# A change to a kernel

A Trainium2 kernel in Tile. Each change is traced through the code before it is run; then its result is given, and at the end why.

## The inputs

From the reference program:

~~~python
D_MODEL = 1024
BATCH = 1
SEQ = 512
DEPTH = 1
CHUNK = 64
D_PLE = 256
D_FF = 2816
D_CONV = 512
CONV_WIDTH = 31
N_HEADS_GLA = 4
D_GLA_K = 256
D_GLA_V = 512
HEAD_K = D_GLA_K // N_HEADS_GLA
HEAD_V = D_GLA_V // N_HEADS_GLA
GATE_RANK = 16
GATE_TAU = 16.0
D_MIX = D_CONV + D_GLA_V
D_IN = 2 * D_CONV + 2 * D_GLA_K + 2 * D_GLA_V + GATE_RANK
EPS = 1e-6
SPLIT_POINTS = (
    D_CONV,
    2 * D_CONV,
    2 * D_CONV + D_GLA_K,
    2 * D_CONV + 2 * D_GLA_K,
    2 * D_CONV + 2 * D_GLA_K + D_GLA_V,
    2 * D_CONV + 2 * D_GLA_K + 2 * D_GLA_V,
)
kernel_name = "hymba_conformer_gla_macaron_block"
_drawn_inputs = setup_inputs
def setup_inputs(seed: int = 0) -> dict:
    key = jax.random.key(seed)
    ks = jax.random.split(key, 24)
    f32 = jnp.float32
    def w(k, shape, fan_in):
        return jax.random.normal(k, shape, f32) * (fan_in ** -0.5)
    def gain(k, shape):
        return 1.0 + 0.05 * jax.random.normal(k, shape, f32)
    def bias(k, shape, scale=0.02):
        return scale * jax.random.normal(k, shape, f32)
    return {
        "x": jax.random.normal(ks[0], (BATCH, SEQ, D_MODEL), f32),
        "p": jax.random.normal(ks[1], (DEPTH, BATCH, SEQ, D_PLE), f32),
        "ffn1_norm": gain(ks[2], (DEPTH, D_MODEL)),
        "ffn1_w_in": w(ks[3], (DEPTH, D_MODEL, 2 * D_FF), D_MODEL),
        "ffn1_w_out": w(ks[4], (DEPTH, D_FF, D_MODEL), D_FF),
        "mix_norm": gain(ks[5], (DEPTH, D_MODEL)),
        "w_in": w(ks[6], (DEPTH, D_MODEL, D_IN), D_MODEL),
        "conv_w": w(ks[7], (DEPTH, CONV_WIDTH, D_CONV), CONV_WIDTH),
        "conv_b": bias(ks[8], (DEPTH, D_CONV)),
        "conv_ln_g": gain(ks[9], (DEPTH, D_CONV)),
        "conv_ln_b": bias(ks[10], (DEPTH, D_CONV)),
        "gate_w_up": w(ks[11], (DEPTH, GATE_RANK, D_GLA_K), GATE_RANK),
        "gate_b": bias(ks[12], (DEPTH, D_GLA_K), 0.1),
        "gla_norm": gain(ks[13], (DEPTH, D_GLA_V)),
        "w_out": w(ks[14], (DEPTH, D_MIX, D_MODEL), D_MIX),
        "ffn2_norm": gain(ks[15], (DEPTH, D_MODEL)),
        "ffn2_w_in": w(ks[16], (DEPTH, D_MODEL, 2 * D_FF), D_MODEL),
        "ffn2_w_out": w(ks[17], (DEPTH, D_FF, D_MODEL), D_FF),
        "ple_norm": gain(ks[18], (DEPTH, D_MODEL)),
        "ple_w_gate": w(ks[19], (DEPTH, D_MODEL, D_MODEL), D_MODEL),
        "ple_w_proj": w(ks[20], (DEPTH, D_PLE, D_MODEL), D_PLE),
        "final_norm": gain(ks[21], (D_MODEL,)),
    }
def setup_inputs(seed=0):
    import zlib
    import numpy as np
    out = dict(_drawn_inputs(seed))
    spreads = {}
    factors = {'conv_b': 4.328,
     'conv_ln_g': 2.813,
     'conv_ln_b': 7.918,
     'gate_b': 4.252,
     'gla_norm': 3.4,
     'ffn2_norm': 3.552,
     'ple_norm': 7.471}
    for name, (base, spread) in spreads.items():
        noise = np.random.default_rng([zlib.crc32(name.encode()), seed]).standard_normal(out[name].shape)
        drawn = base * np.exp(spread * noise) if base else spread * noise
        out[name] = __import__('jax').numpy.asarray(drawn.astype(out[name].dtype))
    for name, factor in factors.items():
        out[name] = (out[name] * factor).astype(out[name].dtype)
    return out
~~~

## The kernel

This version passes the check below.

~~~python
from contextlib import ExitStack
import concourse.bass as bass
import concourse.tile as tile
from concourse import mybir
from concourse.masks import make_identity
from concourse._compat import with_exitstack
F32 = mybir.dt.float32
F32R = mybir.dt.float32r
I32 = mybir.dt.int32
AF = mybir.ActivationFunctionType
ALU = mybir.AluOpType
PSUM = bass.MemoryType.PSUM
P = 128
SEQ = 512
D = 1024
DC = D // P
DFF = 2816
D_CONV = 512
WIDTH = 31
PAD = WIDTH - 1
HK = 64
HV = 128
CH = 64
NCH = SEQ // CH
TB = SEQ // P
RANK = 16
D_PLE = 256
EPS = 1e-6
FFN1_CUTS = ((0, 8), (8, 16), (16, 22))
FFN2_CUTS = ((0, 12), (12, 22))
class Ordered:
    def __init__(self, tc, engine):
        self.tc, self.engine, self.on, self.last = tc, engine, False, None
    def __getattr__(self, name):
        call = getattr(self.engine, name)
        def run(*args, **kwargs):
            inst = call(*args, **kwargs)
            if self.on:
                if self.last is not None:
                    self.behind(inst, self.last)
                self.last = inst
            return inst
        return run
    def behind(self, inst, first):
        self.tc.add_manual_dep(inst.ins, first.ins.name,
                               mybir.DependencyInfo(mybir.DependencyClass.NoSync, mybir.DependencyReason.DATA),
                               reason="order")
@with_exitstack
def block_kernel(ctx: ExitStack, tc: tile.TileContext, a: dict, out: bass.AP):
    nc = tc.nc
    pe, dve, act = (Ordered(tc, e) for e in (nc.tensor, nc.vector, nc.scalar))
    pool = nc.gpsimd
    def in_order(on):
        for e in (pe, dve, act):
            e.on, e.last = on, None
    cp = ctx.enter_context(tc.tile_pool(name="const", bufs=1))
    big = ctx.enter_context(tc.tile_pool(name="big", bufs=1))
    wp = ctx.enter_context(tc.tile_pool(name="w", bufs=1))
    tp = ctx.enter_context(tc.tile_pool(name="tmp", bufs=2))
    pp = ctx.enter_context(tc.tile_pool(name="ps", bufs=8, space=PSUM))
    uid = [0]
    def nm(s):
        uid[0] += 1
        return f"{s}_{uid[0]}"
    NA = 41
    NCV = 4
    def bt(dt=F32, s="a"):
        return big.tile([P, SEQ], dt, tag="A", bufs=NA, name=nm(s))
    def cvt(dt=F32, s="cv"):
        return big.tile([P, SEQ], dt, tag="CV", bufs=NCV, name=nm(s))
    def tmp(s, w=SEQ, dt=F32, bufs=2):
        return tp.tile([P, w], dt, tag=s, bufs=bufs, name=nm(s))
    def bank():
        return pp.tile([P, SEQ], F32, tag="mm", bufs=7, name=nm("ps"))
    def aux():
        return pp.tile([P, SEQ], F32, tag="aux", bufs=1, name=nm("ax"))
    ident = cp.tile([P, P], F32, name="ident")
    make_identity(nc, ident)
    ones = cp.tile([P, 1], F32, name="ones")
    pool.memset(ones, 1.0)
    negh = cp.tile([P, 16], F32, name="negh")
    pool.memset(negh, -0.5)
    vecs = [("ffn1_norm", 8), ("mix_norm", 8), ("ffn2_norm", 8), ("ple_norm", 8),
            ("conv_b", 4), ("conv_ln_g", 4), ("conv_ln_b", 4), ("gate_b", 2), ("gla_norm", 4)]
    nrow = sum(n for _, n in vecs) - 8
    vcols = {}
    def columns(names, n, tile_name, queue):
        row = cp.tile([n, P], F32, name=tile_name + "r")
        col = cp.tile([P, n], F32, name=tile_name)
        r0 = 0
        for name, m in names:
            queue.dma_start(out=row[r0:r0 + m, :], in_=a[name][0].rearrange("(r p) -> r p", p=P))
            for c in range(m):
                vcols[name, c] = col[:, r0 + c:r0 + c + 1]
            r0 += m
        ps = bank()
        pe.transpose(ps[:, 0:n], row, ident[:n, :n])
        return dve.tensor_copy(col, ps[:, 0:n])
    def vec(name, c):
        return vcols[name, c]
    warm = cp.tile([P, 1], F32, name="warm")
    act.copy(warm, ones)
    in_order(True)
    columns(vecs[:1], 8, "vcol1", nc.sync)
    xt = [[None, None] for _ in range(TB)]
    def load_x(e):
        for t in range(TB):
            xt[t][e] = bt(s="x")
            nc.sync.dma_start(out=xt[t][e], in_=a["x"][0, t * P:(t + 1) * P, e * SEQ:(e + 1) * SEQ])
    def split(src, s, alloc=bt):
        hi, lo = alloc(F32R, s + "H"), alloc(F32R, s + "L")
        h_, l_ = hi, lo
        if len(src.shape) == 3:
            h_, l_ = (t.rearrange("p (k c) -> p k c", k=src.shape[1]) for t in (hi, lo))
        act.copy(h_, src)
        dve.tensor_tensor(out=l_, in0=src, in1=h_.bitcast(F32), op=ALU.subtract)
        return hi, lo
    def gsplit(src, g, s):
        hi = bt(F32R, s + "H")
        act.activation(hi, src, AF.Copy, scale=g)
        lo = bt(F32R, s + "L")
        dve.scalar_tensor_tensor(out=lo, in0=src, scalar=g, in1=hi.bitcast(F32),
                                 op0=ALU.mult, op1=ALU.subtract)
        return hi, lo
    def load(src, k0, nk, c0, ncol):
        raw = wp.tile([P, 2048], F32, tag="raw", bufs=2, name=nm("wr"))
        r3 = raw[:, :nk * ncol].rearrange("p (k c) -> p k c", k=nk)
        nc.sync.dma_start(out=r3, in_=src[k0 * P:(k0 + nk) * P, c0:c0 + ncol]
                          .rearrange("(k p) c -> p k c", p=P))
        return r3
    def parts(r3):
        nk, nc_ = r3.shape[1], r3.shape[2]
        hi = wp.tile([P, 1024], F32R, tag="wh", bufs=6, name=nm("wh"))
        lo = wp.tile([P, 1024], F32R, tag="wl", bufs=6, name=nm("wl"))
        h3 = hi[:, :nk * nc_].rearrange("p (k c) -> p k c", k=nk)
        l3 = lo[:, :nk * nc_].rearrange("p (k c) -> p k c", k=nk)
        act.copy(h3, r3)
        dve.tensor_tensor(out=l3, in0=r3, in1=h3.bitcast(F32), op=ALU.subtract)
        return h3, l3
    def weights(src, k0, nk, c0, ncol, cut):
        r3 = load(src, k0, nk, c0, ncol)
        return [parts(r3[:, :, c:c + cut]) for c in range(0, ncol, cut)]
    def weights_k(src, k0, nk, c0):
        r3 = load(src, k0, nk, c0, SEQ)
        return [parts(r3[:, k:k + 2, :]) for k in range(0, nk, 2)]
    def mm3(ps, wh, wl, xh, xl, first, last):
        pe.matmul(ps, wh, xh, start=first, stop=False)
        pe.matmul(ps, wh, xl, start=False, stop=False)
        pe.matmul(ps, wl, xh, start=False, stop=last)
    def ahead(src, c0, ncol):
        r3 = load(src, 0, DC, c0, ncol)
        blocks = []
        for c in range(0, ncol, P):
            w = []
            for k in range(0, DC, 4):
                hi, lo = (bt(F32R, "wa").rearrange("p (k c) -> p k c", k=4) for _ in range(2))
                act.copy(hi, r3[:, k:k + 4, c:c + P])
                dve.tensor_tensor(out=lo, in0=r3[:, k:k + 4, c:c + P], in1=hi.bitcast(F32), op=ALU.subtract)
                w.append((hi, lo))
            blocks.append(w)
        return blocks
    def rows_of(w, k):
        (wh, wl), kk = (w[k // 4], k % 4) if isinstance(w, list) else (w, k)
        return wh[:, kk, :], wl[:, kk, :]
    def zblock(w, x, mid=None):
        ps = bank()
        for k in range(DC):
            if k == 4 and mid is not None:
                mid()
            wh, wl = rows_of(w, k)
            mm3(ps, wh, wl, *x[k], k == 0, k == DC - 1)
        return ps
    def rsqrt_mean(ss, n, w, bufs=3, between=None):
        ms = tmp("ms", 16)[:, :w]
        dve.tensor_scalar(ms, ss, 1.0 / n, EPS, ALU.mult, ALU.add)
        r = tmp("rs0", 16)[:, :w]
        pool.tensor_tensor(out=r, in0=ms, in1=negh[:, :w], op=ALU.pow)
        if between is not None:
            between()
        t = tmp("rs1", 16)[:, :w]
        dve.tensor_tensor(out=t, in0=r, in1=r, op=ALU.mult)
        dve.tensor_tensor(out=t, in0=t, in1=ms, op=ALU.mult)
        dve.tensor_scalar(t, t, -0.5, 1.5, ALU.mult, ALU.add)
        rs = tmp(f"rs{bufs}", 16, bufs=bufs)[:, :w]
        dve.tensor_tensor(out=rs, in0=r, in1=t, op=ALU.mult)
        return rs
    def spread(col, copy=True):
        ps = aux()
        for j in range(TB):
            pe.matmul(ps[:, j * P:(j + 1) * P], col[:, j:j + 1].to_broadcast([P, P]), ident,
                      start=True, stop=True)
        if not copy:
            return ps
        bc = tmp("bc", bufs=3)
        act.copy(bc, ps)
        return bc
    def colsum(srcs):
        ps = aux()
        n = 0
        for s in srcs:
            for j in range(TB):
                pe.matmul(ps[:, n * TB + j:n * TB + j + 1], s[:, j * P:(j + 1) * P], ones,
                          start=True, stop=True)
            n += 1
        if n == 1:
            return ps[:, 0:TB]
        t = tmp("cs", 16)[:, :TB]
        dve.tensor_reduce(out=t, in_=ps[:, :n * TB].rearrange("p (n j) -> p j n", j=TB),
                          axis=mybir.AxisListType.X, op=ALU.add)
        return t
    class Norm:
        def __init__(self):
            self.acc = tmp("sqacc", bufs=1)
            self.n = 0
        def add(self, h):
            if self.n == 0:
                act.activation(self.acc, h, AF.Square)
            else:
                sq = tmp("sq")
                act.activation(sq, h, AF.Square)
                dve.tensor_tensor(out=self.acc, in0=self.acc, in1=sq, op=ALU.add)
            self.n += 1
        def rows(self):
            return rsqrt_mean(colsum([self.acc]), D, TB)
        def finish(self):
            return spread(self.rows())
    ffn1_in = a["ffn1_w_in"][0]
    hT = [big.tile([P, SEQ], F32, tag="H", bufs=DC, name=nm("h")) for _ in range(DC)]
    hg, xps = [], []
    def turn_x(c):
        ps = bank()
        for t in range(TB):
            pe.transpose(ps[:, t * P:(t + 1) * P], xt[t][c // 4][:, (c % 4) * P:(c % 4 + 1) * P], ident)
        xps.append(ps)
    def split_x(c):
        hg.append(gsplit(xps[c], vec("ffn1_norm", c), "hg"))
    def take(ps, w, ks, x, which=(0, 1, 2)):
        for k in ks:
            xh, xl = x[k]
            for i in which:
                pe.matmul(ps, w[i == 2][:, k, :], xl if i == 1 else xh,
                          start=(k == 0 and i == 0), stop=(k == DC - 1 and i == 2))
    ssx = tmp("ssx", 16)
    def square_x(e, ts):
        for t in ts:
            junk = tmp("sq")
            act.activation(junk, xt[t][e], AF.Square, accum_out=ssx[:, 2 * t + e:2 * t + e + 1])
    load_x(0)
    raw_g0 = load(ffn1_in, 0, DC, 0, P)
    load_x(1)
    raw_u0 = load(ffn1_in, 0, DC, DFF, P)
    for c in range(4):
        turn_x(c)
    pg0, pu0 = bank(), bank()
    square_x(0, (0, 1, 2))
    split_x(0)
    split_x(1)
    wg0 = parts(raw_g0)
    raw_g1 = load(ffn1_in, 0, DC, P, P)
    take(pg0, wg0, (0, 1), hg, (0, 1))
    take(pg0, wg0, (0, 1), hg, (2,))
    split_x(2)
    take(pg0, wg0, (2,), hg)
    split_x(3)
    take(pg0, wg0, (3,), hg)
    act.copy(hT[0], xps[0])
    square_x(0, (3,))
    square_x(1, (0, 1))
    dve.tensor_copy(hT[1], xps[1])
    turn_x(4)
    split_x(4)
    turn_x(5)
    take(pg0, wg0, (4,), hg)
    split_x(5)
    act.copy(hT[2], xps[2])
    dve.tensor_copy(hT[3], xps[3])
    wu0 = parts(raw_u0)
    raw_u1 = load(ffn1_in, 0, DC, DFF + P, P)
    turn_x(6)
    take(pg0, wg0, (5,), hg)
    split_x(6)
    turn_x(7)
    take(pu0, wu0, (0, 1), hg)
    take(pg0, wg0, (6,), hg)
    split_x(7)
    take(pu0, wu0, (2, 3), hg)
    take(pg0, wg0, (7,), hg)
    square_x(1, (2, 3))
    take(pu0, wu0, range(4, DC), hg)
    early = (parts(raw_g1), parts(raw_u1))
    for c in range(4, DC, 2):
        act.copy(hT[c], xps[c])
        dve.tensor_copy(hT[c + 1], xps[c + 1])
    def constants():
        columns(vecs[1:], nrow, "vcol", act)
        cwrow = bt(s="cwrow")[0:WIDTH, :]
        act.dma_start(out=cwrow, in_=a["conv_w"][0])
        cw = cp.tile([P, 4 * WIDTH], F32, name="cw")
        ps = bank()
        for c in range(4):
            pe.transpose(ps[:, c * WIDTH:(c + 1) * WIDTH], cwrow[:, c * P:(c + 1) * P], ident[:WIDTH, :WIDTH])
        dve.tensor_copy(cw, ps[:, 0:4 * WIDTH])
        gwu = cp.tile([2 * RANK, 2 * P], F32, name="gwu")
        for i in range(2):
            act.dma_start(out=gwu[i * RANK:(i + 1) * RANK, :], in_=a["gate_w_up"][0])
        mean = cp.tile([P, P], F32, name="mean")
        pool.memset(mean, 1.0 / D_CONV)
        zero = cp.tile([P, HV], F32, name="zero")
        pool.memset(zero, 0.0)
        m1 = cp.tile([P, 4, CH], F32, name="m1")
        m2 = cp.tile([P, 4, CH], F32, name="m2")
        mask = cp.tile([P, 4, CH], I32, name="mask")
        pool.memset(m1, 1.0)
        pool.memset(m2, 1.0)
        pool.affine_select(out=m1, in_=m1, compare_op=ALU.is_gt, fill=0.0, base=0,
                           pattern=[[0, 4], [-1, CH]], channel_multiplier=1)
        pool.affine_select(out=m2, in_=m2, compare_op=ALU.is_gt, fill=0.0, base=-CH,
                           pattern=[[0, 4], [-1, CH]], channel_multiplier=1)
        pool.tensor_copy(mask[0:CH], m1[0:CH])
        pool.tensor_copy(mask[CH:P], m2[CH:P])
        nbias = cp.tile([P, 2], F32, name="nbias")
        for j in range(2):
            dve.tensor_scalar(nbias[:, j:j + 1], vec("gate_b", j), -1.0, None, ALU.mult)
        return cw, gwu, mean, zero, mask, nbias
    made = []
    def first_rows():
        pe.on = False
        s2 = ssx[:, 0:2 * TB].rearrange("p (t e) -> p t e", e=2)
        dve.tensor_tensor(out=ssx[:, 8:8 + TB], in0=s2[:, :, 0], in1=s2[:, :, 1], op=ALU.add)
        made.append(constants())
        in_order(False)
        return spread(rsqrt_mean(ssx[:, 8:8 + TB], D, TB))
    def ffn(w_in, w_out, hg, rows, gname, cuts, early=None, meanwhile={}):
        rsb = None
        norm = Norm()
        nhg = []
        for f0, f1 in cuts:
            acts = []
            for f in range(f0, f1, 2):
                if early is None:
                    wg = weights(w_in, 0, DC, f * P, 2 * P, P)
                    wu = weights(w_in, 0, DC, DFF + f * P, 2 * P, P)
                else:
                    wg, wu = [None, early[0]], [None, early[1]]
                out = [None, None]
                if early is not None:
                    out[0] = pg0, pu0
                    early = None
                for i in range(2):
                    if out[i] is None:
                        out[i] = zblock(wg[i], hg), zblock(wu[i], hg)
                    if rsb is None:
                        out[1] = zblock(wg[1], hg), zblock(wu[1], hg)
                        rsb = rows()
                    pg, pu = out[i]
                    g1 = tmp("g1")
                    dve.tensor_tensor(out=g1, in0=pg, in1=rsb, op=ALU.mult)
                    s = tmp("s")
                    act.activation(s, g1, AF.Silu)
                    u1 = tmp("u1")
                    dve.tensor_tensor(out=u1, in0=pu, in1=rsb, op=ALU.mult)
                    m = tmp("m")
                    dve.tensor_tensor(out=m, in0=u1, in1=s, op=ALU.mult)
                    acts.append(split(m, "act", cvt if f - f0 < 2 else bt))
            nk = (f1 - f0) // 2
            for n in range(0, DC, 2):
                wa = [weights(w_out, f0 + i * nk, nk, n * P, 2 * P, P) for i in range(2)]
                if f1 == cuts[-1][1] and n in meanwhile:
                    meanwhile[n]()
                for i in range(2):
                    ps = bank()
                    for k in range(2 * nk):
                        wh, wl = wa[k // nk][i]
                        mm3(ps, wh[:, k % nk, :], wl[:, k % nk, :], *acts[k],
                            k == 0, k == 2 * nk - 1)
                    h = hT[n + i]
                    dve.scalar_tensor_tensor(out=h, in0=ps, scalar=0.5, in1=h,
                                             op0=ALU.mult, op1=ALU.add)
                    if f1 == cuts[-1][1]:
                        nhg.append(gsplit(h, vec(gname, n + i), "hg"))
                        norm.add(h)
        return nhg, norm
    w_in = a["w_in"][0]
    w_ahead = []
    meanwhile = {2: lambda: w_ahead.append(ahead(w_in, D_CONV, 2 * P)),
                 4: lambda: w_ahead.append(ahead(w_in, 0, 2 * P))}
    hg, norm = ffn(ffn1_in, a["ffn1_w_out"][0], hg, first_rows, "mix_norm", FFN1_CUTS, early, meanwhile)
    cw, gwu, mean, zero, mask, nbias = made[0]
    C_Q, C_K = 2 * D_CONV, 2 * D_CONV + 256
    C_V, C_R, C_G = C_K + 256, C_K + 768, C_K + 1280
    in_order(True)
    def pair(c0):
        r3 = load(w_in, 0, DC, c0, 2 * P)
        return [r3[:, :, i * P:(i + 1) * P] for i in range(2)]
    glu, acc, conv = [], [cvt() for _ in range(4)], []
    def conv_steps(c):
        y, g, tap = acc[c], glu[c], cw[:, c * WIDTH:(c + 1) * WIDTH]
        dve.tensor_scalar(y, g, tap[:, PAD:WIDTH], vec("conv_b", c), ALU.mult, ALU.add)
        yield
        for w in range(PAD):
            late = PAD - w
            dve.scalar_tensor_tensor(out=y[:, late:], in0=g[:, 0:SEQ - late], scalar=tap[:, w:w + 1],
                                     in1=y[:, late:], op0=ALU.mult, op1=ALU.add)
            yield
    turn = [0]
    def taps(n):
        for _ in range(n):
            if not conv:
                return
            i = turn[0] % min(2, len(conv))
            turn[0] += 1
            try:
                next(conv[i])
            except StopIteration:
                conv.pop(i)
    def glu_gate(ps):
        t = tmp("g1")
        dve.tensor_tensor(out=t, in0=ps, in1=rsb, op=ALU.mult)
        sg = tmp("s")
        act.activation(sg, t, AF.Sigmoid)
        return sg
    def glu_value(ps):
        a1 = tmp("u1")
        dve.tensor_tensor(out=a1, in0=ps, in1=rsb, op=ALU.mult)
        return a1
    def glu_out(a1, sg):
        g = bt(s="glu")
        dve.tensor_tensor(out=g, in0=a1, in1=sg, op=ALU.mult)
        glu.append(g)
        conv.append(conv_steps(len(glu) - 1))
    wb, wa = w_ahead
    pb = zblock(wb[0], hg)
    raw_b, raw_a = pair(D_CONV + 2 * P), pair(2 * P)
    graw = wp.tile([P, DC, RANK], F32, tag="graw", bufs=1, name="graw")
    nc.sync.dma_start(out=graw, in_=w_in[:, C_G:C_G + RANK].rearrange("(k p) c -> p k c", p=P))
    gz = bt(s="gz")
    pool.memset(gz, 0.0)
    gw = wp.tile([P, 1024], F32R, tag="wh", bufs=6, name="gw").rearrange("p (k c) -> p k c", k=DC)
    for i in range(2):
        act.copy(gw[:, 4 * i:4 * i + 4, :], gz.rearrange("p (k c) -> p k c", k=4))
    act.copy(gw[:, :, 0:RANK], graw)
    dve.tensor_tensor(out=gw[:, :, RANK:2 * RANK], in0=graw, in1=gw[:, :, 0:RANK].bitcast(F32),
                      op=ALU.subtract)
    w2b = [parts(raw_b[0])]
    pa = zblock(wa[0], hg)
    w2b.append(parts(raw_b[1]))
    rs = rsqrt_mean(colsum([norm.acc]), D, TB)
    mid = []
    pb1 = zblock(wb[1], hg, lambda: mid.append(spread(rs)))
    rsb = mid[0]
    rs2 = tmp("rs2", 16, bufs=1)[:, :TB]
    sg = glu_gate(pb)
    a1 = glu_value(pa)
    w2a = [parts(raw_a[0])]
    glu_out(a1, sg)
    sg = glu_gate(pb1)
    raw_q = pair(C_Q)
    taps(5)
    pa = zblock(wa[1], hg)
    taps(3)
    glu_out(glu_value(pa), sg)
    ps = bank()
    for k in range(DC):
        pe.matmul(ps, gw[:, k, :], hg[k][0], start=(k == 0), stop=False)
        pe.matmul(ps, gw[:, k, :], hg[k][1], start=False, stop=(k == DC - 1))
    glr = bt(s="glr")
    taps(2)
    dve.tensor_tensor(out=glr[0:2 * RANK, :], in0=ps[0:2 * RANK, :], in1=rsb[0:2 * RANK, :], op=ALU.mult)
    w2a.append(parts(raw_a[1]))
    raw_k = pair(C_K)
    pb = zblock(w2b[0], hg)
    taps(6)
    sg = glu_gate(pb)
    pa = zblock(w2a[0], hg)
    wq = [parts(raw_q[0])]
    taps(5)
    glu_out(glu_value(pa), sg)
    pb = zblock(w2b[1], hg)
    wq.append(parts(raw_q[1]))
    raw_v = [load(w_in, 0, 4, C_V, SEQ)]
    taps(6)
    wk = [parts(raw_k[0])]
    sg = glu_gate(pb)
    keep = bt(s="keep")
    pool.memset(keep, 1.0)
    pool.memset(keep.rearrange("p (c t) -> p c t", t=CH)[:, :, 0:1], 0.0)
    gps = []
    for j in range(2):
        ps = bank()
        pe.matmul(ps, gwu[:, j * P:(j + 1) * P], glr[0:2 * RANK, :], start=True, stop=True)
        gps.append(ps)
    pa = zblock(w2a[1], hg)
    mns, exs = [], []
    for j in range(2):
        ab, mn = bt(s="ab"), bt(s="mn")
        act.activation(ab, gps[j], AF.Abs, bias=vec("gate_b", j))
        act.activation(mn, gps[j], AF.Relu, bias=nbias[:, j:j + 1], scale=-1.0)
        mns.append(mn)
        exs.append(ab)
    for ex in exs:
        act.activation(ex, ex, AF.Exp, scale=-1.0)
        act.activation(ex, ex, AF.Ln, bias=1.0)
    cums, epos, eneg, edec, decay, ends = [], [], [], [], [], []
    taps(3)
    for j in range(2):
        dve.tensor_tensor(out=mns[j], in0=mns[j], in1=exs[j], op=ALU.add)
        cum = bt(s="cum")
        dve.tensor_tensor_scan(cum, keep, mns[j], 0.0, op0=ALU.mult, op1=ALU.add)
        en_ = tmp(f"ends{j}", 16, bufs=1)[:, :NCH]
        dve.tensor_scalar(en_, cum.rearrange("p (c t) -> p c t", t=CH)[:, :, CH - 1],
                          -1.0 / 16.0, None, ALU.mult)
        ends.append(en_)
        cums.append(cum)
        ep, en = bt(s="ep"), bt(s="en")
        act.activation(en, cum, AF.Exp, scale=1.0 / 16.0)
        act.activation(ep, cum, AF.Exp, scale=-1.0 / 16.0)
        epos.append(ep)
        eneg.append(en)
        taps(1)
    glu_out(glu_value(pa), sg)
    qdec, qneg, kneg, kpos, kdec = [], [], [], [], []
    def end_decay(j):
        ed = bt(s="ed")
        for c in range(NCH):
            cs = slice(c * CH, (c + 1) * CH)
            act.activation(ed[:, cs], cums[j][:, cs], AF.Exp, bias=ends[j][:, c:c + 1], scale=1.0 / 16.0)
        edec.append(ed)
        dc = cp.tile([P, NCH], F32, name=nm("decay"))
        dve.tensor_copy(dc, epos[j].rearrange("p (c t) -> p c t", t=CH)[:, :, CH - 1])
        decay.append(dc)
    def q_out(j, ps):
        qn, q_a, q_b = bt(s="q"), bt(s="q"), bt(s="q")
        pool.memset(q_b[0:HK, :], 0.0)
        dve.tensor_tensor(out=qn, in0=ps, in1=eneg[j], op=ALU.mult)
        dve.tensor_tensor(out=q_a, in0=ps, in1=epos[j], op=ALU.mult)
        act.copy(q_b[HK:P, :], q_a[HK:P, :])
        pool.memset(q_a[HK:P, :], 0.0)
        qneg.append(qn)
        qdec.extend([q_a, q_b])
    def k_out(j, ps):
        for lst, e in ((kdec, edec), (kneg, eneg), (kpos, epos)):
            t = bt(s="k")
            dve.tensor_tensor(out=t, in0=ps, in1=e[j], op=ALU.mult)
            lst.append(t)
    def vparts(i):
        return parts(raw_v[i // 2][:, 2 * (i % 2):2 * (i % 2) + 2, :])
    q0 = zblock(wq[0], hg)
    wk.append(parts(raw_k[1]))
    raw_v.append(load(w_in, 4, 4, C_V, SEQ))
    end_decay(0)
    taps(5)
    q1 = zblock(wq[1], hg)
    q_out(0, q0)
    wv = [vparts(0)]
    taps(3)
    k0 = zblock(wk[0], hg)
    q_out(1, q1)
    wv.append(vparts(1))
    end_decay(1)
    taps(3)
    k1 = zblock(wk[1], hg)
    k_out(0, k0)
    wv.append(vparts(2))
    taps(2)
    def tokblock(w, t):
        ps = bank()
        ts = slice(t * P, (t + 1) * P)
        for k in range(DC):
            wh, wl = w[k // 2]
            xh, xl = hg[k]
            pe.matmul(ps, xh[:, ts], wh[:, k % 2, :], start=(k == 0), stop=False)
            pe.matmul(ps, xl[:, ts], wh[:, k % 2, :], start=False, stop=False)
            pe.matmul(ps, xh[:, ts], wl[:, k % 2, :], start=False, stop=(k == DC - 1))
        return ps
    vt, kdt = [], []
    dve.tensor_tensor(out=rs2, in0=rs, in1=rs, op=ALU.mult)
    raw_r = [load(w_in, 0, 4, C_R, SEQ)]
    def rparts(i):
        return parts(raw_r[i // 2][:, 2 * (i % 2):2 * (i % 2) + 2, :])
    wr = []
    for t in range(TB):
        if t == 0:
            wv.append(vparts(3))
            raw_r.append(load(w_in, 4, 4, C_R, SEQ))
        ps = tokblock(wv, t)
        if t == 0:
            k_out(1, k1)
        v = bt(s="v")
        act.activation(v, ps, AF.Copy, scale=rs2[:, t:t + 1])
        vt.append(v)
        if t == 0:
            for j in range(2):
                kp = bank()
                for i in range(TB):
                    pe.transpose(kp[:, i * P:(i + 1) * P], kdec[j][:, i * P:(i + 1) * P], ident)
                kd = bt(s="kdt")
                act.copy(kd, kp)
                kdt.append(kd)
        taps(3)
        if t in (1, 2):
            wr.append(rparts(t - 1))
        taps(3)
    sc, states, kvs = [], [[None], [None]], []
    def score(h):
        j, d0 = h // 2, (h % 2) * HK
        s = bt(s="sc").rearrange("p (c t) -> p c t", t=P)
        pool.memset(s, 0.0)
        ps = bank()
        p4 = ps.rearrange("p (u c t) -> p u c t", u=2, t=CH)
        for u, (kk, qq) in enumerate(((kneg[j], qdec[h]), (kpos[j], qneg[j]))):
            for c in range(NCH):
                s0 = (c % 2) * CH
                cs = slice(c * CH, (c + 1) * CH)
                pe.matmul(p4[s0:s0 + CH, u, c // 2, :], kk[d0:d0 + HK, cs], qq[d0:d0 + HK, cs],
                          start=True, stop=True)
        for i in range(2):
            hs = slice(i * CH, (i + 1) * CH)
            act.copy(s[hs, :, hs], p4[hs, 0])
            dve.copy_predicated(s[hs, :, hs], mask[hs], p4[hs, 1])
            taps(1)
        sc.append(s)
    def chunk_sums(j):
        kvb = [bank(), bank()]
        for c in range(NCH - 1):
            s0 = (c % 2) * CH
            for i in range(2):
                h = 2 * j + i
                pe.matmul(kvb[c % 2][i * HK:(i + 1) * HK, (c // 2) * HV:(c // 2 + 1) * HV],
                          kdt[j][s0:s0 + CH, (c // 2) * P + i * HK:(c // 2) * P + (i + 1) * HK],
                          vt[c // 2][s0:s0 + CH, h * HV:(h + 1) * HV], start=True, stop=True)
        kvs.append(kvb)
    def state(j, c):
        st = states[j]
        s4 = st[-1][1] if c % 4 else bt(s="st")
        s = s4[:, (c % 4) * HV:(c % 4 + 1) * HV]
        kv = kvs[j][c % 2][:, (c // 2) * HV:(c // 2 + 1) * HV]
        if c == 0:
            dve.tensor_copy(s, kv)
        else:
            dve.scalar_tensor_tensor(out=s, in0=st[-1][0], scalar=decay[j][:, c:c + 1],
                                     in1=kv, op0=ALU.mult, op1=ALU.add)
        st.append((s, s4))
    score(0)
    chunk_sums(0)
    score(1)
    for c in range(NCH - 1):
        state(0, c)
        if c % 2:
            taps(1)
    chunk_sums(1)
    score(2)
    for c in range(NCH - 1):
        state(1, c)
        if c % 2:
            taps(1)
    score(3)
    wr += [rparts(2), rparts(3)]
    ops = []
    so = tmp("so", 16, bufs=1)
    for t in range(TB):
        ps = bank()
        todo = [(h, None) for h in range(4)]
        todo += [(h, i) for h in range(4) for i in range(2) if t or i or h == 3]
        for n, (h, i) in enumerate(todo):
            vs = slice(h * HV, (h + 1) * HV)
            if i is None:
                pe.matmul(ps[:, vs], sc[h][:, t, :], vt[t][:, vs], start=(n == 0), stop=False)
            else:
                c = 2 * t + i
                pe.matmul(ps[i * CH:(i + 1) * CH, vs], qdec[h][:, c * CH:(c + 1) * CH],
                          states[h // 2][c][0] if c else zero, start=False, stop=(n >= len(todo) - 2))
        junk = tmp("sq")
        for h in range(4):
            vs = slice(h * HV, (h + 1) * HV)
            act.activation(junk[:, vs], ps[:, vs], AF.Square, accum_out=so[:, 4 * t + h:4 * t + h + 1])
        ops.append(ps)
        taps(3)
    by_t = "p (t h) -> p t h"
    so3 = so.rearrange(by_t, h=4)
    dve.tensor_tensor(out=so3, in0=so3, in1=rs2.unsqueeze(2).to_broadcast([P, TB, 4]), op=ALU.mult)
    rso = rsqrt_mean(so, HV * HK, 16, between=lambda: taps(2))
    rso3 = rso.rearrange(by_t, h=4)
    dve.scalar_tensor_tensor(out=rso3, in0=rso3, scalar=HK ** -0.5,
                             in1=rs.unsqueeze(2).to_broadcast([P, TB, 4]), op0=ALU.mult, op1=ALU.mult)
    ytok = []
    for t in range(TB):
        y = bt(s="y")
        for h in range(4):
            vs = slice(h * HV, (h + 1) * HV)
            act.activation(y[:, vs], ops[t][:, vs], AF.Copy, scale=rso[:, 4 * t + h:4 * t + h + 1])
        ytok.append(y)
    mix = [None] * 8
    half = [None] * 8
    def part(ps, w, ks, first, last):
        for k in ks:
            mm3(ps, *rows_of(w, k), *mix[k], first and k == ks[0], last and k == ks[-1])
    def first_part(n, w):
        ps = bank()
        part(ps, w, range(4, 8), True, False)
        half[n] = (w, ps)
    raw_o = [load(a["w_out"][0], 0, DC, n * P, 2 * P) for n in (0, 2)]
    def oparts(n):
        return parts(raw_o[n // 2][:, :, (n % 2) * P:(n % 2 + 1) * P])
    wo = []
    for t in range(TB):
        ps = tokblock(wr, t)
        if t < 2:
            wo.append(oparts(t))
        r = tmp("s")
        act.activation(r, ps, AF.Silu, scale=rs[:, t:t + 1])
        taps(5)
        dve.tensor_tensor(out=ytok[t], in0=ytok[t], in1=r, op=ALU.mult)
    raw_o += [load(a["w_out"][0], 0, DC, n * P, 2 * P) for n in (4, 6)]
    taps(124)
    yps = []
    for h in range(4):
        ps = bank()
        for t in range(TB):
            pe.transpose(ps[:, t * P:(t + 1) * P], ytok[t][:, h * HV:(h + 1) * HV], ident)
        yps.append(ps)
    for h in range(4):
        mix[4 + h] = gsplit(yps[h], vec("gla_norm", h), "yg")
    pbt = [bt(s="ptok") for _ in range(2)]
    ptok = [pbt[t // 2][:, (t % 2) * D_PLE:(t % 2 + 1) * D_PLE] for t in range(TB)]
    for t in range(TB):
        nc.sync.dma_start(out=ptok[t], in_=a["p"][0, 0, t * P:(t + 1) * P, :])
    mub = aux()
    first_part(0, wo[0])
    for c in range(4):
        pe.matmul(mub, mean, acc[c], start=(c == 0), stop=(c == 3))
    wo.append(oparts(2))
    sqs = []
    for c in range(4):
        dve.tensor_tensor(out=acc[c], in0=acc[c], in1=mub, op=ALU.subtract)
        sq = bt(s="lnsq")
        act.activation(sq, acc[c], AF.Square)
        sqs.append(sq)
        if c == 2:
            dve.tensor_tensor(out=sqs[0], in0=sqs[0], in1=sqs[1], op=ALU.add)
    first_part(1, wo[1])
    dve.tensor_tensor(out=sqs[0], in0=sqs[0], in1=sqs[2], op=ALU.add)
    wo.append(oparts(3))
    dve.tensor_tensor(out=sqs[0], in0=sqs[0], in1=sqs[3], op=ALU.add)
    first_part(2, wo[2])
    sums = colsum([sqs[0]])
    rln = rsqrt_mean(sums, D_CONV, TB)
    wo.append(oparts(4))
    first_part(3, wo[3])
    rln = spread(rln, copy=False)
    yc = []
    for c in range(4):
        t = bt(s="yc")
        dve.tensor_tensor(out=t, in0=acc[c], in1=rln, op=ALU.mult)
        act.activation(t, t, AF.Silu, bias=vec("conv_ln_b", c), scale=vec("conv_ln_g", c))
        yc.append(t)
    wo.append(oparts(5))
    for c in range(4):
        mix[c] = split(yc[c], "yc")
    first_part(4, wo[4])
    wo.append(oparts(6))
    first_part(5, wo[5])
    pT = []
    for k in range(2):
        ps = aux()
        for t in range(TB):
            pe.transpose(ps[:, t * P:(t + 1) * P], ptok[t][:, k * P:(k + 1) * P], ident)
        hi, lo = bt(F32R, "pTH"), bt(F32R, "pTL")
        act.copy(hi, ps)
        dve.tensor_tensor(out=lo, in0=ps, in1=hi.bitcast(F32), op=ALU.subtract)
        pT.append((hi, lo))
    first_part(6, wo[6])
    in_order(False)
    norm = Norm()
    nhg = []
    def wout_b(n, w, ps):
        part(ps, w, range(0, 4), False, True)
        h = hT[n]
        dve.tensor_tensor(out=h, in0=ps, in1=h, op=ALU.add)
        nhg.append(gsplit(h, vec("ffn2_norm", n), "hg"))
        norm.add(h)
    for n in range(7):
        wout_b(n, *half[n])
    first_part(7, oparts(7))
    wout_b(7, *half[7])
    hg, norm = ffn(a["ffn2_w_in"][0], a["ffn2_w_out"][0], nhg, norm.finish, "ple_norm", FFN2_CUTS)
    rs = None
    gfin = [bt(s="gfin") for _ in range(2)]
    for i in range(2):
        nc.gpsimd.dma_start(out=gfin[i], in_=a["final_norm"][i * SEQ:(i + 1) * SEQ].partition_broadcast(P))
    hf = [bt(s="hf") for _ in range(TB)]
    ssf = tmp("ssf", 16, bufs=1)
    for e in range(2):
        es = slice(e * SEQ, (e + 1) * SEQ)
        (wph, wpl), = weights(a["ple_w_proj"][0], 0, 2, e * SEQ, SEQ, SEQ)
        wg = [weights(a["ple_w_gate"][0], 2 * i, 2, e * SEQ, SEQ, SEQ)[0] for i in range(4)]
        for t in range(TB):
            ts = slice(t * P, (t + 1) * P)
            pt, pq, ps = bank(), bank(), bank()
            for k in range(2):
                xh, xl = pT[k]
                pe.matmul(pq, xh[:, ts], wph[:, k, :], start=(k == 0), stop=False)
                pe.matmul(pq, xl[:, ts], wph[:, k, :], start=False, stop=False)
                pe.matmul(pq, xh[:, ts], wpl[:, k, :], start=False, stop=(k == 1))
            ppr = tmp("u1")
            act.copy(ppr, pq)
            for c in range(4):
                pe.transpose(pt[:, c * P:(c + 1) * P], hT[4 * e + c][:, ts], ident)
            for k in range(DC):
                wh, wl = wg[k // 2]
                xh, xl = hg[k]
                pe.matmul(ps, xh[:, ts], wh[:, k % 2, :], start=(k == 0), stop=False)
                pe.matmul(ps, xl[:, ts], wh[:, k % 2, :], start=False, stop=False)
                pe.matmul(ps, xh[:, ts], wl[:, k % 2, :], start=False, stop=(k == DC - 1))
            if rs is None:
                rs = norm.rows()
            sg = tmp("s")
            act.activation(sg, ps, AF.Sigmoid, scale=rs[:, t:t + 1])
            dve.tensor_tensor(out=sg, in0=sg, in1=ppr, op=ALU.mult)
            hn = hf[t] if e == 0 else tmp("g1")
            dve.tensor_tensor(out=hn, in0=pt, in1=sg, op=ALU.add)
            junk = tmp("sq")
            act.activation(junk, hn, AF.Square, accum_out=ssf[:, 2 * t + e:2 * t + e + 1])
            if e == 0:
                continue
            st = tmp("st", 16)
            dve.tensor_tensor(out=st[:, 0:1], in0=ssf[:, 2 * t:2 * t + 1],
                              in1=ssf[:, 2 * t + 1:2 * t + 2], op=ALU.add)
            rf = rsqrt_mean(st[:, 0:1], D, 1)
            for i, hh in enumerate((hf[t], hn)):
                y = tmp("m")
                gs = slice(i * SEQ, (i + 1) * SEQ)
                dve.scalar_tensor_tensor(out=y, in0=hh, scalar=rf, in1=gfin[i],
                                         op0=ALU.mult, op1=ALU.mult)
                nc.sync.dma_start(out=out[0, ts, gs], in_=y)
_INS = ["x", "p", "ffn1_norm", "ffn1_w_in", "ffn1_w_out", "mix_norm", "w_in", "conv_w", "conv_b",
        "conv_ln_g", "conv_ln_b", "gate_w_up", "gate_b", "gla_norm", "w_out", "ffn2_norm",
        "ffn2_w_in", "ffn2_w_out", "ple_norm", "ple_w_gate", "ple_w_proj", "final_norm"]
def kernel(**inputs):
    import numpy as np
    import concourse.bacc as bacc
    from concourse.bass_utils import run_bass_kernel_spmd
    nc = bacc.Bacc("TRN2", target_bir_lowering=False, num_devices=1)
    arrays, aps = {}, {}
    for name in _INS:
        v = np.ascontiguousarray(inputs[name])
        arrays[f"in_{name}"] = v
        aps[name] = nc.dram_tensor(f"in_{name}", v.shape, mybir.dt.from_np(v.dtype), kind="ExternalInput").ap()
    out = nc.dram_tensor("out", (1, SEQ, D), F32, kind="ExternalOutput").ap()
    with tile.TileContext(nc) as tc:
        block_kernel(tc, aps, out)
    r = run_bass_kernel_spmd(nc, [arrays], core_ids=[0])
    return r.results[0]["out"]
~~~

## The check

Each version is built for the chip and then run in the instruction-level simulator with its race detector on. The run must end, and the outputs must be finite and agree with the reference within bounds. A version can fail by a data race, a semaphore race, a deadlock, NaN or inf, wrong values, a read of memory that it has not written, or a refusal by the build. The simulator fills memory that was never written with NaN and refuses most reads of bytes that still belong to an earlier tile. Tile gives a tile its slot at its first write; tiles of one tag take their slots in the order in which the code first writes them, while other ready work may be reordered; a deadlock over slots is found when the kernel is built.

## Change 1, to the kernel above

~~~diff
--- before.py
+++ after.py
@@ -128,15 +128,20 @@
         nc.sync.dma_start(out=r3, in_=src[k0 * P:(k0 + nk) * P, c0:c0 + ncol]
                           .rearrange("(k p) c -> p k c", p=P))
         return r3
-    def parts(r3):
+    def high(r3):
         nk, nc_ = r3.shape[1], r3.shape[2]
         hi = wp.tile([P, 1024], F32R, tag="wh", bufs=6, name=nm("wh"))
         lo = wp.tile([P, 1024], F32R, tag="wl", bufs=6, name=nm("wl"))
         h3 = hi[:, :nk * nc_].rearrange("p (k c) -> p k c", k=nk)
         l3 = lo[:, :nk * nc_].rearrange("p (k c) -> p k c", k=nk)
         act.copy(h3, r3)
+        return h3, l3, r3
+    def low(w):
+        h3, l3, r3 = w
         dve.tensor_tensor(out=l3, in0=r3, in1=h3.bitcast(F32), op=ALU.subtract)
         return h3, l3
+    def parts(r3):
+        return low(high(r3))
     def weights(src, k0, nk, c0, ncol, cut):
         r3 = load(src, k0, nk, c0, ncol)
         return [parts(r3[:, :, c:c + cut]) for c in range(0, ncol, cut)]
@@ -160,8 +165,8 @@
             blocks.append(w)
         return blocks
     def rows_of(w, k):
-        (wh, wl), kk = (w[k // 4], k % 4) if isinstance(w, list) else (w, k)
-        return wh[:, kk, :], wl[:, kk, :]
+        part, kk = (w[k // 4], k % 4) if isinstance(w, list) else (w, k)
+        return part[0][:, kk, :], part[1][:, kk, :]
     def zblock(w, x, mid=None):
         ps = bank()
         for k in range(DC):
@@ -429,8 +434,8 @@
         glu.append(g)
         conv.append(conv_steps(len(glu) - 1))
     wb, wa = w_ahead
-    pb = zblock(wb[0], hg)
     raw_b, raw_a = pair(D_CONV + 2 * P), pair(2 * P)
+    pb0 = zblock(wb[0], hg)
     graw = wp.tile([P, DC, RANK], F32, tag="graw", bufs=1, name="graw")
     nc.sync.dma_start(out=graw, in_=w_in[:, C_G:C_G + RANK].rearrange("(k p) c -> p k c", p=P))
     gz = bt(s="gz")
@@ -439,47 +444,52 @@
     for i in range(2):
         act.copy(gw[:, 4 * i:4 * i + 4, :], gz.rearrange("p (k c) -> p k c", k=4))
     act.copy(gw[:, :, 0:RANK], graw)
+    w2b = [high(raw_b[0]), high(raw_b[1])]
+    w2a = [high(raw_a[0]), high(raw_a[1])]
     dve.tensor_tensor(out=gw[:, :, RANK:2 * RANK], in0=graw, in1=gw[:, :, 0:RANK].bitcast(F32),
                       op=ALU.subtract)
-    w2b = [parts(raw_b[0])]
-    pa = zblock(wa[0], hg)
-    w2b.append(parts(raw_b[1]))
-    rs = rsqrt_mean(colsum([norm.acc]), D, TB)
+    low(w2b[0])
+    low(w2b[1])
+    raw_q = pair(C_Q)
     mid = []
-    pb1 = zblock(wb[1], hg, lambda: mid.append(spread(rs)))
-    rsb = mid[0]
+    pa0 = zblock(wa[0], hg, lambda: mid.append(colsum([norm.acc])))
+    rs = rsqrt_mean(mid[0], D, TB, between=lambda: low(w2a[0]))
+    rsb = spread(rs)
     rs2 = tmp("rs2", 16, bufs=1)[:, :TB]
-    sg = glu_gate(pb)
-    a1 = glu_value(pa)
-    w2a = [parts(raw_a[0])]
-    glu_out(a1, sg)
+    dve.tensor_tensor(out=rs2, in0=rs, in1=rs, op=ALU.mult)
+    wq = [high(raw_q[0])]
+    pb1 = zblock(wb[1], hg)
+    sg = glu_gate(pb0)
+    v = glu_value(pa0)
+    low(w2a[1])
+    raw_k = pair(C_K)
+    glu_out(v, sg)
+    taps(3)
     sg = glu_gate(pb1)
-    raw_q = pair(C_Q)
-    taps(5)
-    pa = zblock(wa[1], hg)
-    taps(3)
-    glu_out(glu_value(pa), sg)
+    pa1 = zblock(wa[1], hg)
+    low(wq[0])
+    taps(4)
+    glu_out(glu_value(pa1), sg)
     ps = bank()
     for k in range(DC):
         pe.matmul(ps, gw[:, k, :], hg[k][0], start=(k == 0), stop=False)
         pe.matmul(ps, gw[:, k, :], hg[k][1], start=False, stop=(k == DC - 1))
     glr = bt(s="glr")
-    taps(2)
+    taps(3)
     dve.tensor_tensor(out=glr[0:2 * RANK, :], in0=ps[0:2 * RANK, :], in1=rsb[0:2 * RANK, :], op=ALU.mult)
-    w2a.append(parts(raw_a[1]))
-    raw_k = pair(C_K)
     pb = zblock(w2b[0], hg)
-    taps(6)
+    wq.append(high(raw_q[1]))
+    taps(7)
     sg = glu_gate(pb)
     pa = zblock(w2a[0], hg)
-    wq = [parts(raw_q[0])]
+    wk = [high(raw_k[0])]
+    low(wq[1])
+    raw_v = [load(w_in, 0, 4, C_V, SEQ)]
     taps(5)
     glu_out(glu_value(pa), sg)
     pb = zblock(w2b[1], hg)
-    wq.append(parts(raw_q[1]))
-    raw_v = [load(w_in, 0, 4, C_V, SEQ)]
+    low(wk[0])
     taps(6)
-    wk = [parts(raw_k[0])]
     sg = glu_gate(pb)
     keep = bt(s="keep")
     pool.memset(keep, 1.0)
@@ -495,13 +505,13 @@
         ab, mn = bt(s="ab"), bt(s="mn")
         act.activation(ab, gps[j], AF.Abs, bias=vec("gate_b", j))
         act.activation(mn, gps[j], AF.Relu, bias=nbias[:, j:j + 1], scale=-1.0)
+        act.activation(ab, ab, AF.Exp, scale=-1.0)
+        act.activation(ab, ab, AF.Ln, bias=1.0)
         mns.append(mn)
         exs.append(ab)
-    for ex in exs:
-        act.activation(ex, ex, AF.Exp, scale=-1.0)
-        act.activation(ex, ex, AF.Ln, bias=1.0)
+    wk.append(high(raw_k[1]))
     cums, epos, eneg, edec, decay, ends = [], [], [], [], [], []
-    taps(3)
+    taps(4)
     for j in range(2):
         dve.tensor_tensor(out=mns[j], in0=mns[j], in1=exs[j], op=ALU.add)
         cum = bt(s="cum")
@@ -542,49 +552,55 @@
             t = bt(s="k")
             dve.tensor_tensor(out=t, in0=ps, in1=e[j], op=ALU.mult)
             lst.append(t)
-    def vparts(i):
-        return parts(raw_v[i // 2][:, 2 * (i % 2):2 * (i % 2) + 2, :])
+    def rows4(raw, i):
+        return raw[i // 2][:, 2 * (i % 2):2 * (i % 2) + 2, :]
     q0 = zblock(wq[0], hg)
-    wk.append(parts(raw_k[1]))
+    low(wk[1])
     raw_v.append(load(w_in, 4, 4, C_V, SEQ))
+    wv = [high(rows4(raw_v, i)) for i in range(2)]
     end_decay(0)
     taps(5)
     q1 = zblock(wq[1], hg)
     q_out(0, q0)
-    wv = [vparts(0)]
-    taps(3)
+    low(wv[0])
+    low(wv[1])
+    raw_r = [load(w_in, 0, 4, C_R, SEQ)]
+    wv.append(high(rows4(raw_v, 2)))
+    end_decay(1)
+    taps(2)
     k0 = zblock(wk[0], hg)
     q_out(1, q1)
-    wv.append(vparts(1))
-    end_decay(1)
-    taps(3)
+    wv.append(high(rows4(raw_v, 3)))
+    taps(5)
     k1 = zblock(wk[1], hg)
     k_out(0, k0)
-    wv.append(vparts(2))
+    low(wv[2])
+    low(wv[3])
+    raw_r.append(load(w_in, 4, 4, C_R, SEQ))
     taps(2)
     def tokblock(w, t):
         ps = bank()
         ts = slice(t * P, (t + 1) * P)
         for k in range(DC):
-            wh, wl = w[k // 2]
+            wh, wl = w[k // 2][:2]
             xh, xl = hg[k]
             pe.matmul(ps, xh[:, ts], wh[:, k % 2, :], start=(k == 0), stop=False)
             pe.matmul(ps, xl[:, ts], wh[:, k % 2, :], start=False, stop=False)
             pe.matmul(ps, xh[:, ts], wl[:, k % 2, :], start=False, stop=(k == DC - 1))
         return ps
-    vt, kdt = [], []
-    dve.tensor_tensor(out=rs2, in0=rs, in1=rs, op=ALU.mult)
-    raw_r = [load(w_in, 0, 4, C_R, SEQ)]
-    def rparts(i):
-        return parts(raw_r[i // 2][:, 2 * (i % 2):2 * (i % 2) + 2, :])
-    wr = []
+    vt, kdt, wr = [], [], []
     for t in range(TB):
-        if t == 0:
-            wv.append(vparts(3))
-            raw_r.append(load(w_in, 4, 4, C_R, SEQ))
         ps = tokblock(wv, t)
         if t == 0:
+            wr += [high(rows4(raw_r, i)) for i in range(2)]
             k_out(1, k1)
+            taps(5)
+        elif t == 1:
+            low(wr[0])
+            low(wr[1])
+            taps(4)
+        else:
+            taps(8)
         v = bt(s="v")
         act.activation(v, ps, AF.Copy, scale=rs2[:, t:t + 1])
         vt.append(v)
@@ -596,10 +612,6 @@
                 kd = bt(s="kdt")
                 act.copy(kd, kp)
                 kdt.append(kd)
-        taps(3)
-        if t in (1, 2):
-            wr.append(rparts(t - 1))
-        taps(3)
     sc, states, kvs = [], [[None], [None]], []
     def score(h):
         j, d0 = h // 2, (h % 2) * HK
@@ -654,7 +666,7 @@
         if c % 2:
             taps(1)
     score(3)
-    wr += [rparts(2), rparts(3)]
+    wr += [high(rows4(raw_r, i)) for i in (2, 3)]
     ops = []
     so = tmp("so", 16, bufs=1)
     for t in range(TB):
@@ -674,7 +686,9 @@
             vs = slice(h * HV, (h + 1) * HV)
             act.activation(junk[:, vs], ps[:, vs], AF.Square, accum_out=so[:, 4 * t + h:4 * t + h + 1])
         ops.append(ps)
-        taps(3)
+        if t in (1, 2):
+            low(wr[t + 1])
+        taps(2)
     by_t = "p (t h) -> p t h"
     so3 = so.rearrange(by_t, h=4)
     dve.tensor_tensor(out=so3, in0=so3, in1=rs2.unsqueeze(2).to_broadcast([P, TB, 4]), op=ALU.mult)
@@ -699,18 +713,18 @@
         part(ps, w, range(4, 8), True, False)
         half[n] = (w, ps)
     raw_o = [load(a["w_out"][0], 0, DC, n * P, 2 * P) for n in (0, 2)]
-    def oparts(n):
-        return parts(raw_o[n // 2][:, :, (n % 2) * P:(n % 2 + 1) * P])
-    wo = []
+    def ohigh(n):
+        return high(raw_o[n // 2][:, :, (n % 2) * P:(n % 2 + 1) * P])
+    wo = [ohigh(0), ohigh(1)]
     for t in range(TB):
         ps = tokblock(wr, t)
-        if t < 2:
-            wo.append(oparts(t))
         r = tmp("s")
         act.activation(r, ps, AF.Silu, scale=rs[:, t:t + 1])
+        if t < 2:
+            low(wo[t])
         taps(5)
         dve.tensor_tensor(out=ytok[t], in0=ytok[t], in1=r, op=ALU.mult)
-    raw_o += [load(a["w_out"][0], 0, DC, n * P, 2 * P) for n in (4, 6)]
+    raw_o.append(load(a["w_out"][0], 0, DC, 4 * P, 2 * P))
     taps(124)
     yps = []
     for h in range(4):
@@ -725,10 +739,10 @@
     for t in range(TB):
         nc.sync.dma_start(out=ptok[t], in_=a["p"][0, 0, t * P:(t + 1) * P, :])
     mub = aux()
-    first_part(0, wo[0])
     for c in range(4):
         pe.matmul(mub, mean, acc[c], start=(c == 0), stop=(c == 3))
-    wo.append(oparts(2))
+    first_part(0, wo[0])
+    wo += [ohigh(2), ohigh(3)]
     sqs = []
     for c in range(4):
         dve.tensor_tensor(out=acc[c], in0=acc[c], in1=mub, op=ALU.subtract)
@@ -737,27 +751,29 @@
         sqs.append(sq)
         if c == 2:
             dve.tensor_tensor(out=sqs[0], in0=sqs[0], in1=sqs[1], op=ALU.add)
+    low(wo[2])
+    dve.tensor_tensor(out=sqs[0], in0=sqs[0], in1=sqs[2], op=ALU.add)
+    dve.tensor_tensor(out=sqs[0], in0=sqs[0], in1=sqs[3], op=ALU.add)
     first_part(1, wo[1])
-    dve.tensor_tensor(out=sqs[0], in0=sqs[0], in1=sqs[2], op=ALU.add)
-    wo.append(oparts(3))
-    dve.tensor_tensor(out=sqs[0], in0=sqs[0], in1=sqs[3], op=ALU.add)
+    low(wo[3])
+    raw_o.append(load(a["w_out"][0], 0, DC, 6 * P, 2 * P))
+    wo += [ohigh(4), ohigh(5)]
     first_part(2, wo[2])
-    sums = colsum([sqs[0]])
-    rln = rsqrt_mean(sums, D_CONV, TB)
-    wo.append(oparts(4))
+    rln = rsqrt_mean(colsum([sqs[0]]), D_CONV, TB, between=lambda: low(wo[4]))
     first_part(3, wo[3])
     rln = spread(rln, copy=False)
+    wo.append(ohigh(6))
     yc = []
     for c in range(4):
         t = bt(s="yc")
         dve.tensor_tensor(out=t, in0=acc[c], in1=rln, op=ALU.mult)
         act.activation(t, t, AF.Silu, bias=vec("conv_ln_b", c), scale=vec("conv_ln_g", c))
         yc.append(t)
-    wo.append(oparts(5))
+    low(wo[5])
     for c in range(4):
         mix[c] = split(yc[c], "yc")
     first_part(4, wo[4])
-    wo.append(oparts(6))
+    low(wo[6])
     first_part(5, wo[5])
     pT = []
     for k in range(2):
@@ -780,7 +796,9 @@
         norm.add(h)
     for n in range(7):
         wout_b(n, *half[n])
-    first_part(7, oparts(7))
+    w7 = ohigh(7)
+    low(w7)
+    first_part(7, w7)
     wout_b(7, *half[7])
     hg, norm = ffn(a["ffn2_w_in"][0], a["ffn2_w_out"][0], nhg, norm.finish, "ple_norm", FFN2_CUTS)
     rs = None
~~~

### Trace

1. Hunks in diff order.
 - `parts` becomes `high` (both `wp.tile` calls, `act.copy`) plus `low` (the `dve.tensor_tensor` subtract). Tags wh and wl stay at `bufs=6`.
 - `rows_of` and `tokblock` index a 3-tuple.
 - GLU section: loads, `high`, `low`, `zblock`, `colsum`, `spread`, `rs2` and `taps` are moved. Tags raw (2 slots), wh, wl, aux, mm.
 - Gate section: Exp and Ln move into the first loop; `wk[1]` is high there.
 - q/k/v section: `rows4`, earlier `high`, `raw_r` loads moved.
 - Token loop, score and output loops: `wr` highs and lows moved.
 - Output projection: `ohigh`, highs before lows, `raw_o[3]` loaded later, `ohigh(6)` moved up.
 - Tail: `w7` is split into high and low.

2. Tuple shape. `part[0][:, kk, :], part[1][:, kk, :]` takes h3 and l3 from either a 2-tuple (`ahead`) or a 3-tuple. Blocks from `ahead` are lists, so `isinstance(w, list)` still separates them. `tokblock` uses `w[k // 2][:2]`. In `ffn`, `parts` returns two items, as the unpacking there needs. No fault.

3. Is every lo written before its first matmul?
 - w2b[0] and w2b[1] are low before any `zblock` on them. w2a[0] is low inside `between`, and w2a[1] before `raw_k`.
 - wq[0] is low after `pa1`, wq[1] before `pb = zblock(w2b[1], hg)`. wk[0] is low after that block, and wk[1] after q0 and before k1.
 - wv[0..3] are all low before `tokblock(wv, 0)`.
 - wr[0] and wr[1] are low at t = 1 of the v loop. `low(wr[t + 1])` for t = 1, 2 covers wr[2] and wr[3].
 - wo[0] and wo[1] are low in the `tokblock(wr, t)` loop. wo[2] to wo[6] are each low before their `first_part`.
 Every read has its writer ahead of it.

4. Raw slots, two. Numbering the loads: R1 raw_b, R2 raw_a, R3 raw_q, R4 raw_k, R5/R6 raw_v, R7/R8 raw_r, R9..R12 raw_o. Load n needs load n-2 fully read.
 - R3 follows `low(w2b[1])`, and R4 follows `low(w2a[1])`.
 - R5 follows `low(wq[1])`, and R6 follows `low(wk[1])`.
 - R7 follows `low(wv[1])`, and R8 follows `low(wv[3])`.
 - R9 needs wr[0] and wr[1] low (v loop). R10 needs wr[3] low (output loop, t = 2). Both come earlier.
 - R11 follows the loop with `low(wo[1])`, and R12 follows `low(wo[3])`.
 Each release stands earlier in the code, so raw cannot close a cycle by itself.

5. The aux bank has one slot. `colsum([norm.acc])` is called in the middle of `zblock(wa[0])`. Its only reader is the first `tensor_scalar` in `rsqrt_mean`, and `spread(rs)` comes after that. `low(w2a[0])` in `between` needs only act copies already issued. Later `mub` is read by four subtracts ahead of `colsum([sqs[0]])`. No cycle.

6. wh slots, six, first writes in code order: 1 gw, 2-3 w2b, 4-5 w2a, 6-7 wq, 8-9 wk, 10-13 wv, 14-17 wr, 18 wo0, 19 wo1, 20 wo2, 21 wo3, 22 wo4, 23 wo5, 24 wo6, 25 w7. Tile n needs a slot that one of the tiles before it has released, which is tile n-6's where they are released in this order.
 - First: 7 (wq1) needs gw, whose matmuls precede `zblock(w2b[0], hg)`, and `wq.append(high(raw_q[1]))` follows that. Met.
 - Middle: 12 (wv2) needs wq0, read by q0 earlier. 14 (wr0) needs wk0, read by k0 earlier. 16 (wr2) needs wv0, whose last reader is `tokblock(wv, 3)`, before `score`. Met.
 - Late: 20 to 23 (wo2..wo5) need wr0..wr3, read by the `tokblock(wr, t)` loop. Met.

7. Does tile 24, wo6, find a slot? It needs wo0 (18), or another of the six tiles before it, released. `first_part(0, wo[0])` reads only k = 4..7. It stores `half[n] = (w, ps)`, and `wout_b` calls `part(ps, w, range(0, 4), False, True)` on the same w. So the last reader of wo0 is `wout_b(0, ...)`. The same holds for wo1..wo5, each with its own `wout_b`. At `wo.append(ohigh(6))` all six wh slots hold wo0..wo5, and no earlier instruction frees one.

8. Is a later release already enough to deadlock? Before the change, `oparts(6)` also was a seventh tile. There it stood after `mix[c] = split(yc[c], "yc")`. `in_order(False)` precedes `wout_b`, so its matmuls carry no manual edge behind `first_part(6)`. Tile may issue `wout_b(0)` while wo6 waits, provided mix[0..3] exist. That resolved the shortage: all act and dve work for mix[0..3] was ahead of the blocked copy.

9. In the changed code the order is `rln = spread(rln, copy=False)`, `wo.append(ohigh(6))`, then the `yc` loop with `act.activation(t, t, AF.Silu, ...)`, then `split(yc[c], "yc")` with its `act.copy`. `in_order(True)` still holds, so `Ordered` puts each act instruction behind the previous one by `add_manual_dep`. Therefore:
 - the act copy of wo6 waits for wo0's slot;
 - wo0's slot waits for `wout_b(0)`;
 - `wout_b(0)` reads mix[0..3] through `mm3(ps, *rows_of(w, k), *mix[k], ...)`;
 - mix[0] waits for `act.copy(h_, src)` and the Silu;
 - both sit behind the wo6 copy on the act chain.
 The cycle is closed.

10. Can another path break it? The manual edges bind the scheduler as well as the queue, and the Trainium skill describes ScalarE's queue as strict FIFO. The wo1..wo5 releases need mix[0..3] in the same way. The tag stays at six slots, and slots of one tag go in the code's order of first writes, so wo6 cannot come after wo0's last reader. The `ffn` tiles and gw are long gone and would not add a slot.

11. wl for comparison: wo0..wo5 fill six wl slots by `low(wo[5])`, and `low(wo[6])` is on dve after the mix splits. That tag alone would resolve as in step 8; only wh closes the cycle.

12. Remaining places, briefly. Exp and Ln per j act in place on `ab` after Abs. `rs2` is written before its first read. The bank holders `half[0..6]` still use seven mm banks, and `half[7]` waits for `wout_b(0)`, with no order forced at that point. No earlier fault appears.

13. Forecast: the fault is certain on every schedule, since the slot count and the act chain are fixed. The wo6 copy waits for wo0's last reader, which waits for act work placed behind that copy. The slot cycle should be reported while the kernel is built, before any value is computed.

Verdict before the run: it deadlocks (chance of passing: 3 in 100).

### Result

The version deadlocked.

~~~text
DeadlockException: Deadlock detected!
Tile wh_746_4084 (needed by I-4086, InstTensorCopy from kernel.py::37) is waiting for a slot of tag 'wh' of pool 'w' (bufs=6); all of that tag's slots are held by wh_695_3782, wh_697_3785, wh_724_3993, wh_726_3996, wh_734_4031, wh_736_4034.
Tile ax_765_4152 (needed by I-4153, InstMatmult from kernel.py::37) is waiting for a slot of tag 'aux' of pool 'ps' (bufs=1); all of that tag's slots are held by ax_762_4143.
Tile wr_802_4361 (needed by I-4362, InstDMACopy from kernel.py::128) is waiting for a slot of tag 'raw' of pool 'w' (bufs=2); all of that tag's slots are held by wr_733_4029, wr_797_4351.
If the tiles on a line above must be live at the same time, raise bufs= for their tag or give some of them another tag.
  line 867, in kernel: with tile.TileContext(nc) as tc:
~~~

## Trying a fix

Steps 7 to 9 found this: `wh_746_4084` is wo6, and the six holders are wo0 to wo5. The set-off line is `wo.append(ohigh(6))` above the `yc` loop. This repair puts that act copy behind the Silus and `split(yc[c], "yc")`; the aux and raw lines follow from it.

~~~diff
--- before.py
+++ after.py
@@ -763,5 +763,4 @@
     first_part(3, wo[3])
     rln = spread(rln, copy=False)
-    wo.append(ohigh(6))
     yc = []
     for c in range(4):
@@ -774,4 +773,5 @@
         mix[c] = split(yc[c], "yc")
     first_part(4, wo[4])
+    wo.append(ohigh(6))
     low(wo[6])
     first_part(5, wo[5])
~~~

With the wo6 copy after the splits, all of `mix[0..3]` exists before the act chain blocks. `wout_b(0)` has no manual edge and already owns its bank, so it can run and free wo0 for both wh and wl. `w7` then follows `wout_b(1)`. No tile count grows. The remaining risk is a fault later in the build, or a race or wrong value that the build failure hid; the moved lows and `rs2` recount as sound. Chance of passing: 91 in 100.

The patched version passed the check.

The run confirms that placing wo6's copy after the splits frees the build, and the whole patched version passed, though it was not run on a chip. The patch cures the fault for the check. It gives up one part of the change: `ohigh(6)` ahead of the Silus. A seventh `wh` slot could keep that early copy, at 4 KiB more per partition; no run tested whether it fits.

## Why change 1 failed

A tag has as many slots as its `bufs`, and a slot comes free only after its holder's last access, read or write. An instruction held in code order must not wait for a slot whose release needs work chained behind it. The rule comes from the code's slot counts and `Ordered`. Before the change the seventh copy also waited, but `wo.append(oparts(6))` stood after the `mix[c]` splits, so nothing `wout_b(0)` needed was behind it.

On a chip. The build stops while the instructions are being ordered, so no program exists and nothing reaches a chip.

The trace in hindsight. Step 9 decided it, on step 7's count of six holders. Step 8 also holds: the patched version puts the copy back after the splits and passed. Step 10's "slots of one tag go in the code's order of first writes, so wo6 cannot come after wo0's last reader" gives a wrong reason: that order ranks `wo[6]` only against other `wh` tiles, and it is the act chain that keeps its copy ahead of the work `wout_b(0)` needs. Step 4 holds, though its list stops at R12. The next load, the first of `ffn2_w_in`, needs R11, whose last reader is `low(wo[5])`. The load after it needs R12, still to be read for `wo[6]` and `w7`, so it waits on the `wh` cycle.

To carry over. When a split or reordering moves a tile's first write earlier on an engine held in code order, list which tiles hold the tag's slots then, and, if no slot is free, check that some holder's last access is neither chained behind that write nor needs work that is.
